# A change to a kernel

A Trainium2 kernel in Tile. Each change is traced through the code before it is run; then its result is given, and at the end why.

## The inputs

From the reference program:

~~~python
D_MODEL = 1024
BATCH = 1
SEQ = 256
DEPTH = 1
CHUNK = 64
Q_BLOCK = 128
MEM_LEN = 256
MEM_HEADS = 4
MEM_DIM = D_MODEL // MEM_HEADS
FOX_DIM = 64
FOX_W = D_MODEL // 4
FOX_HEADS = FOX_W // FOX_DIM
DIFF_QK_DIM = 32
DIFF_V_DIM = 2 * DIFF_QK_DIM
DIFF_W = D_MODEL // 4
DIFF_HEADS = DIFF_W // DIFF_V_DIM
HGRN_DIM = 128
HGRN_W = D_MODEL - FOX_W - DIFF_W
HGRN_HEADS = HGRN_W // HGRN_DIM
MIX_W = FOX_W + DIFF_W + HGRN_W
IN_SIZES = (FOX_W, FOX_W, FOX_W, FOX_HEADS, DIFF_W, DIFF_W, DIFF_W, HGRN_W, HGRN_W, HGRN_W, HGRN_W)
IN_W = sum(IN_SIZES)
N_EXPERTS = 16
N_GROUPS = 4
EXPERTS_PER_GROUP = N_EXPERTS // N_GROUPS
TOP_K = 2
EXPERT_FF = D_MODEL // 2
ALPHA = (2 * DEPTH) ** 0.25
BETA = (8 * DEPTH) ** -0.25
LN_EPS = 1e-5
kernel_name = 'hybrid_fox_diff_hgrn2_moe_encoder'
_drawn_inputs = setup_inputs
def setup_inputs(seed: int = 0) -> dict:
    key = jax.random.key(seed)
    ks = jax.random.split(key, 26)
    f32 = jnp.float32
    def nrm(k, shape, scale):
        return jax.random.normal(k, shape, f32) * scale
    d = D_MODEL
    return {
        'x': nrm(ks[0], (BATCH, SEQ, d), 1.0),
        'mem': nrm(ks[1], (BATCH, MEM_LEN, d), 1.0),
        'ln_in_g': 1.0 + nrm(ks[2], (d,), 0.02),
        'ln_in_b': nrm(ks[3], (d,), 0.02),
        'w_in': nrm(ks[4], (DEPTH, d, IN_W), d ** -0.5),
        'fox_fb': jax.random.uniform(ks[5], (DEPTH, FOX_HEADS), f32, 1.0, 3.0),
        'lam_q1': nrm(ks[6], (DEPTH, DIFF_QK_DIM), 0.1),
        'lam_k1': nrm(ks[7], (DEPTH, DIFF_QK_DIM), 0.1),
        'lam_q2': nrm(ks[8], (DEPTH, DIFF_QK_DIM), 0.1),
        'lam_k2': nrm(ks[9], (DEPTH, DIFF_QK_DIM), 0.1),
        'diff_norm_g': 1.0 + nrm(ks[10], (DEPTH, DIFF_V_DIM), 0.02),
        'hgrn_lb': nrm(ks[11], (DEPTH, HGRN_W), 0.1),
        'hgrn_norm_g': 1.0 + nrm(ks[12], (DEPTH, HGRN_DIM), 0.02),
        'w_out': nrm(ks[13], (DEPTH, MIX_W, d), BETA * MIX_W ** -0.5),
        'mem_wq': nrm(ks[14], (DEPTH, d, d), d ** -0.5),
        'mem_wk': nrm(ks[15], (DEPTH, d, d), d ** -0.5),
        'mem_wv': nrm(ks[16], (DEPTH, d, d), d ** -0.5),
        'mem_wo': nrm(ks[17], (DEPTH, d, d), BETA * d ** -0.5),
        'router_w': nrm(ks[18], (d, N_EXPERTS), d ** -0.5),
        'router_b': nrm(ks[19], (N_EXPERTS,), 0.01),
        'w1': nrm(ks[20], (DEPTH, N_EXPERTS, d, EXPERT_FF), d ** -0.5),
        'w3': nrm(ks[21], (DEPTH, N_EXPERTS, d, EXPERT_FF), d ** -0.5),
        'w2': nrm(ks[22], (DEPTH, N_EXPERTS, EXPERT_FF, d), BETA * EXPERT_FF ** -0.5),
        'ln_g': 1.0 + nrm(ks[23], (DEPTH, 3, d), 0.02),
        'ln_b': nrm(ks[24], (DEPTH, 3, d), 0.02),
    }
def setup_inputs(seed=0):
    import zlib
    import numpy as np
    out = dict(_drawn_inputs(seed))
    spreads = {}
    factors = {'lam_q1': 2.692,
     'lam_k1': 2.687,
     'lam_k2': 8.0,
     'diff_norm_g': 3.487,
     'hgrn_norm_g': 3.507}
    for name, (base, spread) in spreads.items():
        noise = np.random.default_rng([zlib.crc32(name.encode()), seed]).standard_normal(out[name].shape)
        drawn = base * np.exp(spread * noise) if base else spread * noise
        out[name] = jnp.asarray(drawn.astype(out[name].dtype))
    for name, factor in factors.items():
        out[name] = (out[name] * factor).astype(out[name].dtype)
    return out
~~~

## The kernel

This version passes the check below. Parts that the changes do not touch are left out, as marked.

~~~python
import math
from contextlib import ExitStack
import concourse.bass as bass
import concourse.tile as tile
from concourse import mybir
from concourse.masks import make_identity
from concourse._compat import with_exitstack
F32 = mybir.dt.float32
F32R = mybir.dt.float32r
BF = mybir.dt.bfloat16
I32 = mybir.dt.int32
AF = mybir.ActivationFunctionType
OP = mybir.AluOpType
AX = mybir.AxisListType
PSUM = bass.MemoryType.PSUM
P = 128
T = 256
D = 1024
KT = 8
NE = 16
FF = 512
CAP = 64
ALPHA = 2.0 ** 0.25
IALPHA = 1.0 / ALPHA
EPS = 1e-5
LAM_INIT = 0.2
NEG = -1e30
# ... lines 28 to 34 stand in the diff
    ctx: ExitStack,
    tc: tile.TileContext,
    x, mem, ln_in_g, ln_in_b, w_in, fox_fb, lam_q1, lam_k1, lam_q2, lam_k2,
    diff_norm_g, hgrn_norm_g, w_out, mem_wq, mem_wk, mem_wv, mem_wo,
    router_w, router_b, w1, w3, w2, ln_g, ln_b,
    out,
    dbg=None,
):
    nc = tc.nc
    V, S, G, TE = nc.vector, nc.scalar, nc.gpsimd, nc.tensor
    def tap(name, ap):
        if dbg is not None and name in dbg:
# ... lines 47 to 53 left out
    const = ctx.enter_context(tc.tile_pool(name="const", bufs=1))
    small = ctx.enter_context(tc.tile_pool(name="small", bufs=3))
    keep = ctx.enter_context(tc.tile_pool(name="keep", bufs=1))
    ringa = ctx.enter_context(tc.tile_pool(name="ringa", bufs=1))
    ps_ctx = ExitStack()
    pp_ = ps_ctx.enter_context(tc.tile_pool(name="pp", bufs=1, space=PSUM))
    pools = [None]
    ws = ctx.enter_context(tc.tile_pool(name="ws", bufs=1))
    xa = ctx.enter_context(tc.tile_pool(name="xa", bufs=1))
    mix_ctx = ExitStack()
    mix = mix_ctx.enter_context(tc.tile_pool(name="mix", bufs=1, side="right"))
    NA, NB_ = 3, 8
    cnt = [0]
    class Ring:
        def __init__(self, slots):
            self.slots, self.pos = slots, 0
        def next(self, n=SLOT):
            pool, tag, bufs = self.slots[self.pos % len(self.slots)]
            self.pos += 1
            cnt[0] += 1
            return pool.tile([P, n], F32, tag=tag, name=f"w_{cnt[0]}", bufs=bufs)
    class Slots:
# ... lines 76 to 79 left out
        def get(self, name):
# ... lines 81 to 83 left out
            cnt[0] += 1
            t = self.pool.tile(self.shape, self.dt, tag=tag, name=f"{name}_{cnt[0]}", bufs=1)
# ... lines 86 to 93 left out
        def put(self, t):
            self.free.append(self.held.pop(id(t))[0])
    b1 = Slots(pp_, "b1", 2, [P, 512])
    b2 = Slots(pp_, "b2", 2, [P, 1024])
    bj = Slots(pp_, "bj", 2, [P, 512])
    x4 = Slots(mix, "x4", 2, [P, 1024])
    ring = Ring([(ringa, f"wa{i}", 1) for i in range(NA)])
    def t8(tag, dt=F32):
        cnt[0] += 1
        return xa.tile([P, KT, T], dt, tag=f"t8{tag}", name=f"t8{tag}_{cnt[0]}", bufs=1)
    def sm(shape, name, dt=F32, bufs=3):
        cnt[0] += 1
        return small.tile(shape, dt, tag=f"sm_{'_'.join(map(str, shape))}_{dt}", name=f"{name}_{cnt[0]}", bufs=bufs)
# ... lines 107 to 115 stand in the diff
        nc.sync.dma_start(mt[:, tb, :], mem[tb * P:(tb + 1) * P, :])
    rows0 = []
    for i, a in enumerate((ln_in_g, ln_in_b)):
        rows0.append(x4.get(f"row{i}"))
        S.dma_start(rows0[i][0:1, :], a.unsqueeze(0))
    def load_w(src, c0, n, parts=1):
        t = ring.next()
        tv = t[:, :KT * n].rearrange("p (k n) -> p k n", k=KT)
        sv = src[:, c0:c0 + n].rearrange("(k p) n -> p k n", p=P)
        for i in range(parts):
            k = slice(i * KT // parts, (i + 1) * KT // parts)
            nc.sync.dma_start(tv[:, k, :], sv[:, k, :])
        return t, n
    S.preload_act_table_set("natural_log_exp_and_others")
    ident = const.tile([P, P], F32, tag="ident", name="ident")
    make_identity(nc, ident)
    epsc = const.tile([P, 2], F32, tag="epsc", name="epsc")
    G.memset(epsc[:, 0:1], EPS)
    G.memset(epsc[:, 1:2], EPS * IALPHA * IALPHA)
    gb0 = ws.tile([P, 2, D], F32, tag="act", name="gb0", bufs=1)
    for i in range(2):
        G.partition_broadcast(gb0[:, i, :], rows0[i][0:1, :])
        x4.put(rows0[i])
    def load_gb(ln, t):
        gb = t.rearrange("p (a d) -> p a d", a=2)
        for i, a in enumerate((ln_g, ln_b)):
            nc.sync.dma_start(gb[:, i, :], a[0, ln:ln + 1, :].to_broadcast([P, D]))
        return gb
    def rsqrt(dst, v, eps_ap, eps, n, beside=None):
        l = sm([P, n], "rs_l")
        S.activation(l, v, AF.Ln, bias=eps_ap)
        S.activation(dst, l, AF.Exp, scale=-0.5)
# ... lines 148 to 150 left out
        V.scalar_tensor_tensor(a, v, eps, dst, op0=OP.add, op1=OP.mult)
        V.tensor_mul(a, a, dst)
        V.tensor_scalar(a, a, -0.5, 1.5, op0=OP.mult, op1=OP.add)
        V.tensor_mul(dst, dst, a)
    def ln_rows(dst, z, st, gb, eps_i, eps, then=None):
        mv = sm([P, 2], "mv")
        V.bn_aggr(mv, st)
        r = sm([P, 1], "rstd")
        def first(half):
            c = slice(512 * half, 512 * half + 512)
            zc = z[half] if isinstance(z, list) else z[:, c]
            V.scalar_tensor_tensor(dst[:, c], zc, mv[:, 0:1], gb[:, 0, c], op0=OP.subtract, op1=OP.mult)
        rsqrt(r, mv[:, 1:2], epsc[:, eps_i:eps_i + 1], eps, 1, lambda: first(0))
        for half in range(2):
            c = slice(512 * half, 512 * half + 512)
            if half:
                first(1)
            V.scalar_tensor_tensor(dst[:, c], dst[:, c], r, gb[:, 1, c], op0=OP.mult, op1=OP.add)
# ... lines 169 to 171 left out
    def do_split(full, a):
        hi, lo = a
        S.copy(hi, full)
        V.tensor_sub(lo, full, hi.bitcast(F32))
    def to_T(src, tb, a=None, full=None, ps=b1):
        c0, c1 = tb * P, (tb + 1) * P
        pss = []
        for half in range(2):
            o = ps1("tr") if pools[0] else (yield from ps.need("tr"))
            for k in range(4):
                kt = 4 * half + k
                TE.transpose(o[:, k * P:(k + 1) * P], src[:, kt * P:(kt + 1) * P], ident)
            pss.append(o)
        yield
        for half, o in enumerate(pss):
# ... lines 187 to 190 left out
            elif half == 0:
                S.copy(full[:, k0:k1, c0:c1], i)
            else:
                V.tensor_copy(full[:, k0:k1, c0:c1], i)
            if not pools[0]:
                ps.put(o)
    def split_w(j, half):
        t, n = j.w
        if half == 0:
            cnt[0] += 1
            i = n_split[0] // 2 % 2
            j.ws = tuple(ws.tile([P, SLOT], F32R, tag=f"{tag}{i}", name=f"{tag}_{cnt[0]}", bufs=1) for tag in ("wh", "wl"))
        sl = slice(half * 4 * n, (half + 1) * 4 * n)
        S.copy(j.ws[0][:, sl], t[:, sl])
        on(f"wl.{j.key}.{half}", V).tensor_sub(j.ws[1][:, sl], t[:, sl], j.ws[0][:, sl].bitcast(F32))
    def parts(j):
        return tuple(a[:, :KT * j.n].rearrange("p (k n) -> p k n", k=KT) for a in j.ws)
    def proj_a(o, w, cb, a):
        wh, wl = w
        ah, al = a
        c = slice(cb * P, (cb + 1) * P)
        for kt in range(KT):
            TE.matmul(o, wh[:, kt, c], ah[:, kt, :], start=(kt == 0), stop=False)
            TE.matmul(o, wh[:, kt, c], al[:, kt, :], start=False, stop=False)
        for kt in range(KT):
            TE.matmul(o, wl[:, kt, c], ah[:, kt, :], start=False, stop=(kt == KT - 1))
    def proj_b(o, w, tb, a, part=range(KT), first=True, last=True):
        wh, wl = w
        ah, al = a
        c = slice(tb * P, (tb + 1) * P)
        for n, kt in enumerate(part):
            TE.matmul(o, ah[:, kt, c], wh[:, kt, :], start=(first and n == 0), stop=False)
            TE.matmul(o, al[:, kt, c], wh[:, kt, :], start=False, stop=False)
        for n, kt in enumerate(part):
            TE.matmul(o, ah[:, kt, c], wl[:, kt, :], start=False, stop=(last and n == len(part) - 1))
    PLACE = {}
    for eng, names in ((V, VECTOR), (S, SCALAR), (G, POOL)):
# ... lines 228 to 230 left out
    def copy(name, usual, dst, src):
        eng = on(name, usual)
        (eng.copy if eng is S else eng.tensor_copy)(dst, src)
# ... lines 234 to 236 left out
    class Halves:
        def __init__(self, lo, hi):
            self.t = lo, hi
        def __getitem__(self, i):
# ... lines 241 to 243 left out
            return self.t[k.start // 4][p, slice(k.start % 4, k.stop - k.start // 4 * 4), c]
    def act(dt=F32R):
        cnt[0] += 1
        return ws.tile([P, KT, T], dt, tag="act", name=f"act_{cnt[0]}", bufs=1)
    def act4(dt=F32R):
        cnt[0] += 1
        return ws.tile([P, 4, T], dt, tag="act4", name=f"act4_{cnt[0]}", bufs=2)
# ... lines 251 to 253 left out
        def __init__(self, name, src, c0, n, half, after=None):
# ... lines 255 to 270 left out
    def tick():
        todo = list(active)
        while todo:
            blocked, moved = [], False
            for g in todo:
                n = len(active)
                try:
                    if next(g) == WAIT:
                        blocked.append(g)
# ... lines 280 to 287 left out
    def run_half(half, beside=tick, first=False):
# ... lines 289 to 297 left out
        if half:
            j.after(j)
            done.add(j.name)
            n_run[0] += 1
    def run(n=1, extra=None, first=False):
        for _ in range(n):
# ... lines 304 to 313 left out
    def finish(g):
        for _ in g:
            pass
    def until(*names):
        while not all(n in done for n in names):
# ... lines 319 to 321 left out
    def job_a(name, src, c0, a, evac):
# ... lines 323 to 329 left out
        jobs.append(Job(name, src, c0, 256, half, after))
    def job_b(name, src, c0, a, evac):
# ... lines 332 to 338 left out
        jobs.append(Job(name, src, c0, 256, half, after))
    def to(name, eng, dst):
        return lambda ps: copy(name, eng, dst, ps)
# ... lines 342 to 344 left out
    memT = t8("D", F32R), t8("E", F32R)
# ... lines 346 to 351 left out
    dq = mix.tile([P, 2, T], F32, tag="dq", name="dq")
    dk = mix.tile([P, 2, T], F32, tag="dk", name="dk")
    dv = mix.tile([P, 2, 256], F32, tag="dv", name="dv")
    lf = mix.tile([P, 2, 4], F32, tag="lf", name="lf")
    h = keep.tile([P, 2, D], F32, tag="h", name="h")
# ... lines 357 to 363 left out
    def hf_chain(i, ps):
# ... lines 365 to 370 left out
        S.activation(e, e, AF.Exp, scale=-1.0)
        S.activation(e, e, AF.Ln, bias=1.0)
        yield
        V.scalar_tensor_tensor(l, psv, 0.0, e, op0=OP.min, op1=OP.subtract)
        V.scalar_tensor_tensor(e, psv, -1.0, l, op0=OP.mult, op1=OP.add)
# ... lines 376 to 378 left out
        V.tensor_tensor_scan(c.rearrange("p a t -> p (a t)"), ones_seg.rearrange("p a b -> p (a b)"),
                             l.rearrange("p a t -> p (a t)"), 0.0, op0=OP.mult, op1=OP.add)
        G.tensor_sub(hck[:, 2 * i:2 * i + 2, :], c, e)
        x4.put(t)
        done.add(f"hc{i}")
    def job_hf(i):
# ... lines 385 to 392 left out
        jobs.append(Job(f"hf{i}", w_in, 2052 + 256 * i, 256, half, after))
    def job_fv():
# ... lines 395 to 398 left out
        def after(j):
            for tb, ps in enumerate(j.pss):
                V.tensor_add(lf[:, tb, :], ps[:, 256:260], fb)
                copy("fv", V, fv[:, tb, :], ps[:, :256])
                bj.put(ps)
            fe = sm([P, 2, 4], "fe", bufs=1)
            S.activation(fe, lf, AF.Abs)
            S.activation(fe, fe, AF.Exp, scale=-1.0)
            S.activation(fe, fe, AF.Ln, bias=1.0)
            V.scalar_tensor_tensor(lf, lf, 0.0, fe, op0=OP.min, op1=OP.subtract)
        jobs.append(Job("fv", w_in, 512, 260, half, after))
    def job_hi(i):
        job_b(f"hi{i}", w_in, 2564 + 256 * i, hT,
              lambda ps: copy(f"hi{i}", V, hv()[:, :, 256 * i:256 * i + 256], ps))
# ... lines 413 to 422 left out
        S.activation(e, e, AF.Exp, scale=-1.0)
        S.activation(e, e, AF.Ln, bias=1.0)
        yield
        V.scalar_tensor_tensor(e, psv, 0.0, e, op0=OP.min, op1=OP.subtract)
# ... lines 427 to 446 left out
    sts = {}
    def res_mm(ln, j, i, tb, a):
        proj_b(j.ps[:, :256], parts(j), tb, a)
    def res_out(ln, j, i, tb, ps=None):
        c = slice(256 * i, 256 * i + 256)
        if (ln, tb) not in sts:
            sts[ln, tb] = const.tile([P, 4, 6], F32, tag=f"st{tb}", name=f"st{ln}{tb}")
# ... lines 454 to 467 left out
    yTs, h1T, at = [], [], []
# ... lines 469 to 502 left out
    for _ in range(WARM0):
# ... lines 504 to 510 left out
    def ln_in_chain(tb):
        st = sm([P, 2, 6], "st", bufs=2)
        for c in range(2):
            V.bn_stats(st[:, c, :], xz[:, tb, c * 512:(c + 1) * 512])
# ... lines 515 to 527 left out
    G.memset(rowU, 1.0)
    G.affine_select(out=rowU[:, 0, :], in_=rowU[:, 0, :], compare_op=OP.is_ge, fill=0.0,
                    base=0, pattern=[[1, P]], channel_multiplier=-1)
    rowG = mix.tile([P, 2, P], F32, tag="rowG", name="rowG")
    G.memset(rowG, 8.0)
    G.affine_select(out=rowG[:, 1, :], in_=rowG[:, 1, :], compare_op=OP.is_gt, fill=0.0,
                    base=0, pattern=[[-1, P]], channel_multiplier=1)
    foxm = mix.tile([P, 2, 2, P], BF, tag="foxm", name="foxm")
    G.memset(foxm, 0.0)
    for i in range(2):
        G.affine_select(out=foxm[:, i, 1, :], in_=foxm[:, i, 1, :], compare_op=OP.is_ge,
                        fill=NEG, base=0, pattern=[[-1, P]], channel_multiplier=1)
    dfm = mix.tile([P, 3, P], BF, tag="dfm", name="dfm")
    G.memset(dfm, 0.0)
    for i in (0, 2):
        G.memset(dfm[0:64, i, 64:128], NEG)
    LEVELS = [128, 64, 32, 16, 8, 4, 2]
    lmask = {}
    for B in LEVELS[2:]:
        hb = B // 2
        m = mix.tile([P, P // B, hb], BF, tag=f"lm{B}", name=f"lm{B}")
        G.memset(m, 1.0)
        G.affine_select(out=m, in_=m, compare_op=OP.is_ge, fill=0.0, base=0,
                        pattern=[[-B, P // B], [0, hb]], channel_multiplier=1)
        G.affine_select(out=m, in_=m, compare_op=OP.is_ge, fill=0.0, base=hb - 1,
# ... lines 553 to 555 left out
    G.memset(ones_seg, 1.0)
    G.memset(ones_seg[:, :, 0:1], 0.0)
    strict = const.tile([P, 2, P], BF, tag="strict", name="strict")
    G.memset(strict, 1.0)
    G.affine_select(out=strict[:, 0, :], in_=strict[:, 0, :], compare_op=OP.is_gt, fill=0.0,
                    base=0, pattern=[[1, P]], channel_multiplier=-1)
    iota1 = const.tile([P, CAP], F32, tag="iota1", name="iota1")
    G.iota(iota1, pattern=[[1, CAP]], base=1, channel_multiplier=0,
           allow_small_or_imprecise_dtypes=True)
    grp16 = const.tile([P, NE], F32, tag="grp16", name="grp16")
    G.iota(grp16, pattern=[[1, 4], [0, 4]], base=0, channel_multiplier=0,
           allow_small_or_imprecise_dtypes=True)
    iota16 = const.tile([P, NE], F32, tag="iota16", name="iota16")
    G.iota(iota16, pattern=[[1, NE]], base=0, channel_multiplier=0,
           allow_small_or_imprecise_dtypes=True)
    blk1 = mix.tile([P, P], F32, tag="blk1", name="blk1")
    G.memset(blk1, 0.0)
    for i in range(2):
        G.memset(blk1[64 * i:64 * i + 64, 64 * i:64 * i + 64], 1.0 / 64)
# ... lines 575 to 578 left out
    G.memset(hA[:, :1024], 0.0)
    def apply_level(sp, B):
# ... lines 581 to 583 left out
        if B >= 64:
            for b in range(P // B):
                r = slice(b * B, b * B + hB)
                copy(f"A{B}", V, o[r, :, b, :], i[r, :, b, :])
# ... lines 588 to 590 left out
    def level_chain(B):
# ... lines 592 to 595 left out
        if B <= 64:
            mid = cv[:, :, hB - 1:hB]
            on(f"K{B}", G).tensor_sub(xv[:, :, :hB], bc(mid, hB), kv[:, :, :hB])
            on(f"Q{B}", G).tensor_sub(xv[:, :, hB:], cv[:, :, hB:], bc(mid, hB))
            yield
            S.activation(X, X, AF.Exp)
        elif B == 128:
            G.tensor_sub(xv[:, :, :64], bc(cv[:, :, 63:64], 64), kv[:, :, :64])
# ... lines 604 to 606 left out
        else:
            s01 = sm([P, 4, 1], "s01", bufs=1)
            V.tensor_add(s01, cv[:, :, 63:64], cv[:, :, 127:128])
            G.tensor_sub(xv[:, :, :64], bc(s01, 64), kv[:, :, :64])
            G.tensor_sub(xv[:, :, 64:128], bc(cv[:, :, 127:128], 64), kv[:, :, 64:128])
            G.tensor_add(xv[:, :, 192:256], cv[:, :, 192:256], bc(cv[:, :, 191:192], 64))
# ... lines 613 to 624 left out
        else:
            for n in range(8):
                c = slice(n * P, (n + 1) * P)
# ... lines 628 to 631 left out
        if B == 256:
            copy("A01", S, A01, sp.rearrange("p (n t) -> p n t", n=4))
# ... lines 634 to 638 left out
    def diag_chain():
        sp = yield from b2.need("Sd")
        kf, qf = (a.rearrange("p a t -> p (a t)") for a in (hk(), hq()))
        for n in range(8):
            c = slice(n * P, (n + 1) * P)
# ... lines 644 to 649 left out
    def hgrn_chain():
# ... lines 651 to 661 left out
        for tb in range(2):
            for n in range(4):
                c = slice(n * P, (n + 1) * P)
# ... lines 665 to 673 left out
        S.activation(sq, po, AF.Square, scale=math.sqrt(1.0 / 128))
# ... lines 675 to 685 left out
        for n in range(8):
            TE.transpose(pt[:, n * P:(n + 1) * P], sq[:, n * P:(n + 1) * P], ident)
# ... lines 688 to 690 left out
        for tb in range(2):
            o = pt[:, tb * 512:tb * 512 + 512].rearrange("p (n t) -> p n t", n=4)
            hi, lo = (a[:, 4:8, tb * P:(tb + 1) * P] for a in yTs)
            S.activation(hi, o, AF.Copy, scale=vc[:, 0:1])
            V.scalar_tensor_tensor(lo, o, vc[:, 0:1], hi.bitcast(F32), op0=OP.mult, op1=OP.subtract)
            yield
        b2.put(pt)
    def y_ready():
        yield from until("hq0", "hq1", "hg0", "hg1", "hf0", "hf1", "hi0", "hi1", "dq", "dk", "dv", "fq", "fk", "fv")
        if not yTs:
            yTs.extend((t8("B", F32R), t8("C", F32R)))
    def softmax_rows(ps_view, dst_view, nh, scale, name):
        mx = sm([P, nh], name + "mx")
        V.reduce_max(mx, ps_view, axis=AX.X)
        nm = sm([P, nh], name + "nm")
        V.tensor_scalar_mul(nm, mx, -scale)
        se = sm([P, nh], name + "se")
        for i in range(nh):
            S.activation(dst_view[:, i], ps_view[:, i], AF.Exp, scale=scale,
                         bias=nm[:, i:i + 1], accum_out=se[:, i:i + 1])
        return se
    def fox_chain():
        yield from until("fv", "fq", "fk")
        L = mix.tile([P, 4, 3, P], F32, tag="w6", name="L", bufs=1)
        for hd in range(4):
            G.tensor_scalar(L[:, hd, 0:2, :], rowU, lf[:, 0, hd:hd + 1], None, op0=OP.mult)
            G.tensor_scalar(L[:, hd, 2, :], rowU[:, 0, :], lf[:, 1, hd:hd + 1], None, op0=OP.mult)
        yield
        yield
        fP = mix.tile([P, 1536], F32, tag="fP", name="fP", bufs=1)
        pvs = []
        for tb in range(2):
            psl = yield from b2.need("fl")
            ns = P * (tb + 1)
            tq = slice(tb * P, (tb + 1) * P)
            banks = [psl[:, par * 512:par * 512 + 2 * ns] for par in range(2)]
            for par in range(2):
                bv = banks[par]
                mrhs = foxm[:, :, 1, :] if tb == 0 else foxm.rearrange("p a b t -> p (a b t)")
                TE.matmul(bv if tb else bv.rearrange("p (a t) -> p a t", a=2), identb, mrhs,
                          start=True, stop=False)
            for pr in range(2):
                for par in range(2):
                    rows = slice(64 * par, 64 * par + 64)
                    TE.matmul(banks[par][:, pr * ns:(pr + 1) * ns], fq[rows, pr, tq], fk[rows, pr, :ns],
                              start=False, stop=False)
            for pr in range(2):
                for par in range(2):
                    hd = 2 * pr + par
                    o = banks[par][:, pr * ns:(pr + 1) * ns]
                    last = pr == 1
                    if tb == 0:
                        TE.matmul(o, L[:, hd, 0, :], rowG[:, 1, :], start=False, stop=last)
                    else:
                        TE.matmul(o[:, :P], L[:, hd, 1, :], rowG[:, 1, :], start=False, stop=False)
                        TE.matmul(o, L[:, hd, 2, :], rowG.rearrange("p a t -> p (a t)"),
                                  start=False, stop=last)
# ... lines 748 to 750 left out
            psv = psl.rearrange("p (a c) -> p a c", a=2)[:, :, :2 * ns].rearrange(
# ... lines 752 to 757 left out
            for hh in range(4):
                S.activation(pv[:, hh, :], psv[:, hh // 2, hh % 2, :], AF.Exp, scale=0.125,
                             bias=nm[:, hh:hh + 1], accum_out=se[:, hh:hh + 1])
            b2.put(psl)
            pvs.append((pv, se, ns))
# ... lines 763 to 768 left out
        PT = mix.tile([P, 1536], F32, tag="w6", name="PT", bufs=1)
        PT0 = PT[:, :1024].rearrange("p (h t) -> p h t", h=4)
        PT1 = PT[:, 1024:1536].rearrange("p (h t) -> p h t", h=4)
        for tb, sb in ((0, 0), (1, 0), (1, 1)):
            pt = yield from b1.need("fpt")
            for hh in range(4):
                TE.transpose(pt[:, hh * P:(hh + 1) * P], pvs[tb][0][:, hh, sb * P:(sb + 1) * P], ident)
            yield
            ptv = pt.rearrange("p (h t) -> p h t", h=4)
            copy(f"PT{tb}{sb}", V if sb else S, PT1 if sb else PT0[:, :, tb * P:(tb + 1) * P], ptv)
# ... lines 779 to 781 left out
        for pr in range(2):
            py = yield from b1.need("fy")
            for par in range(2):
                hd, hh = 2 * pr + par, 2 * par + pr
# ... lines 786 to 790 left out
            do_split(py[:, :T], [a[:, pr:pr + 1, :].rearrange("p a t -> p (a t)") for a in yTs])
# ... lines 792 to 794 left out
    def diff_prep():
# ... lines 796 to 800 left out
        V.reduce_sum(ls, lamv[:, 0:2, :], axis=AX.X)
        S.activation(ls, ls, AF.Exp)
        lam = mix.tile([P, 1], F32, tag="lam", name="lam")
        V.scalar_tensor_tensor(lam, ls[:, 0:1], LAM_INIT, ls[:, 1:2], op0=OP.add, op1=OP.subtract)
        dst["lam"], dst["g"] = lam, dg8
    de = Slots(mix, "de", 2, [P, 2, 384])
    dT_ = Slots(mix, "dT", 2, [P, 384])
    dy_ = Slots(mix, "dy", 2, [P, 1024])
    def diff_chain(hd):
        j, hj = hd // 2, hd % 2
        e = yield from de.need("e")
        psl = yield from b2.need("dl")
# ... lines 813 to 826 stand in the diff
        mx = sm([P, 2, 2], "dmx")
        for tb in range(2):
            V.reduce_max(mx[:, :, tb], psv[:, :, cs[tb]], axis=AX.X)
        V.tensor_scalar_mul(mx, mx, -DSC)
        se = sm([P, 2, 2], "dse")
        for tb in range(2):
            for m in range(2):
                S.activation(e[:, m, cs[tb]], psv[:, m, cs[tb]], AF.Exp, scale=DSC,
                             bias=mx[:, m, tb:tb + 1], accum_out=se[:, m, tb:tb + 1])
        b2.put(psl)
        yield
        V.reciprocal(se, se)
        V.tensor_scalar(se[:, 1, :], se[:, 1, :], dst["lam"], None, op0=OP.mult)
        for tb in range(2):
            V.tensor_scalar(e[:, 1, cs[tb]], e[:, 1, cs[tb]], se[:, 1, tb:tb + 1], None, op0=OP.mult)
        for tb in range(2):
            V.scalar_tensor_tensor(e[:, 0, cs[tb]], e[:, 0, cs[tb]], se[:, 0, tb:tb + 1], e[:, 1, cs[tb]],
                                   op0=OP.mult, op1=OP.subtract)
        yield
        pt = yield from b1.need("dpt")
        for q, c0 in enumerate((0, 128, 256)):
            TE.transpose(pt[:, q * P:(q + 1) * P], e[:, 0, c0:c0 + P], ident)
# ... lines 849 to 851 left out
        copy(f"dT{hd}", S, dT, pt[:, :384])
# ... lines 853 to 856 left out
        rows = slice(64 * hj, 64 * hj + 64)
        o = dyp[rows, :T]
# ... lines 859 to 863 left out
        if hj == 0:
# ... lines 865 to 867 left out
        copy(f"dy{hd}", S, dst[j][rows, :T], o)
        b1.put(dyp)
        if hj == 0:
# ... lines 871 to 881 left out
        S.activation(rs, rs, AF.Exp, scale=-0.5)
# ... lines 883 to 885 left out
        V.tensor_scalar(s2, s2, -0.5, 1.5, op0=OP.mult, op1=OP.add)
        V.tensor_mul(rs, rs, s2)
        V.scalar_tensor_tensor(y, y, dst["g"], rs, op0=OP.mult, op1=OP.mult)
# ... lines 889 to 892 left out
    def diffs():
        yield from until("dq", "dk")
# ... lines 895 to 904 left out
    rb_pool = ctx.enter_context(tc.tile_pool(name="ringb", bufs=1, side="right"))
    ering = Ring([(rb_pool, f"wb{i}", 1) for i in range(NB_ - 1)])
    gb1 = load_gb(0, rb_pool.tile([P, 2048], F32, tag=f"wb{NB_ - 1}", name="gb1", bufs=1))
    PIECES = {(NE - 1, 4): 2, (NE - 1, 5): 4}
    def load_chunk(e, i, r=None):
        tv = (r or ering).next(2048).rearrange("p (k n) -> p k n", k=4)
# ... lines 911 to 920 left out
    for pr in range(NE // 2):
        echunks += [(2 * pr + ee, i) for ee in range(2) for i in range(4)]
        echunks += [(2 * pr + ee, 4 + i) for i in range(2) for ee in range(2)]
    n_chunk = [0]
    experts = [[[None] * 6 for _ in range(2)] for _ in range(NE // 2)]
    def expert_chunks(n):
        for _ in range(min(n, len(echunks) - n_chunk[0])):
# ... lines 928 to 930 left out
    def expert_ahead(pr):
        expert_chunks(12 * (pr + 1) - n_chunk[0])
# ... lines 933 to 939 left out
    def ln1_chain(tb):
        yield from ln_rows(h[:, tb, :], xz[:, tb, :], sts[0, tb], gb1, 1, EPSA)
# ... lines 942 to 949 left out
    def mem_chain(hd):
        psl = yield from b2.need("ml")
        qT = hold["qT"]
        for tb in range(2):
            for kk in range(2):
                TE.matmul(psl[:, tb * 256:(tb + 1) * 256], qT[:, 2 * hd + kk, tb * P:(tb + 1) * P],
# ... lines 956 to 958 left out
        se = softmax_rows(psl[:, :512].rearrange("p (b s) -> p b s", b=2), pv, 2, 1.0 / 16, "m")
        b2.put(psl)
# ... lines 961 to 965 left out
        for sb in range(2):
            for tb in range(2):
                TE.transpose(pt[:, sb * T + tb * P:sb * T + (tb + 1) * P], pv[:, tb, sb * P:(sb + 1) * P], ident)
        yield
        copy(f"pT{hd}", S if hd % 2 else V, pT, pt.rearrange("p (s t) -> p s t", s=2))
# ... lines 971 to 975 left out
        for dd in range(2):
            d = 2 * hd + dd
            for sb in range(2):
                TE.matmul(pa[:, dd * T:(dd + 1) * T], hold["mv"][:, sb, d * P:(d + 1) * P],
# ... lines 980 to 986 left out
    ering.slots += [(rb_pool, f"wb{NB_ - 1}", 1)] + [(xa, f"t8{t}", 1) for t in "DE"]
    mem = [mem_chain(hd) for hd in range(4)]
    def go(*heads):
# ... lines 990 to 995 left out
    for hd in range(3):
        run_half(0, nothing)
        go(hd, hd)
        run_half(1, nothing)
        if hd:
            go(hd - 1)
        go(hd, hd)
# ... lines 1003 to 1010 left out
    def part(n, hd):
        for tb in range(2):
            proj_b(js[n].ps[:, tb * 256:(tb + 1) * 256], parts(js[n]), tb, at, range(2 * hd, 2 * hd + 2),
                   hd == 0 and tb == 0, hd == 3 and tb == 1)
    go(0, 3, 1, 3)
    part(0, 0)
    go(2, 2)
    part(0, 1)
    go(3, 3)
    splits_ahead(2 * i + 4)
    part(0, 2)
    go(3, 3)
    part(1, 0)
    part(1, 1)
    part(0, 3)
    finish(mem[2])
    finish(mem[3])
    ering.slots += [(xa, f"t8{t}", 1) for t in "FB"]
    expert_chunks(NB_ + 4 - n_chunk[0])
    splits_ahead(2 * i + 6)
    for tb in range(2):
        res_out(1, js[0], 0, tb, js[0].ps[:, tb * 256:(tb + 1) * 256])
    part(1, 2)
    part(1, 3)
    splits_ahead(2 * i + 8)
    for tb in range(2):
# ... lines 1037 to 1049 left out
    pgT = const.tile([P, 2, P], F32R, tag="pgT", name="pgT")
    poh = const.tile([P, 2, 2 * P], F32R, tag="poh", name="poh")
    gs8 = const.tile([P, 2, 8], F32, tag="gs8", name="gs8")
    V.memset(gs8, NEG)
    pp = pp_.tile([P, 1024], F32, tag="b20", name="pos", bufs=1)
    lgs = [pp_.tile([P, 1024], F32, tag="b21", name="lg", bufs=1)]
    def logits(tb, kts):
        lg = lgs[tb][:, :NE]
        for kt in kts:
            TE.matmul(lg, h2T[:, kt, tb * P:(tb + 1) * P], rw[:, kt, :], start=(kt == 0), stop=(kt == KT - 1))
    def route(tb):
        z = sm([P, NE], "z")
        S.activation(z, lgs[tb][:, :NE], AF.Exp, scale=-1.0)
# ... lines 1063 to 1068 left out
        biased = sm([P, 4, 4], "biased", bufs=2)
# ... lines 1070 to 1072 left out
        s6 = sm([P, 4, 6], "s6", bufs=2)
# ... lines 1074 to 1092 left out
        V.tensor_scalar(pen, grp16, f8[:, 0:1], NEG, op0=OP.not_equal, op1=OP.mult)
# ... lines 1094 to 1098 left out
        V.tensor_scalar(se, iota16, f8[:, 0:1], None, op0=OP.is_equal)
        yield
        V.scalar_tensor_tensor(se, iota16, f8[:, 1:2], se, op0=OP.is_equal, op1=OP.add)
# ... lines 1102 to 1107 left out
        yield
        V.scalar_tensor_tensor(pos[:, tb, :], o, 1.0, selb[:, tb, :], op0=OP.add, op1=OP.mult)
        yield
    def gates(tb):
        oh = sm([P, NE], "oh")
        V.tensor_mul(oh, selb[:, tb, :], scores[:, tb, :])
        gsum = sm([P, 1], "gsum")
        V.reduce_sum(gsum, oh, axis=AX.X)
        V.reciprocal(gsum, gsum)
        V.tensor_scalar(gate[:, tb, :], oh, gsum, IALPHA, op0=OP.mult, op1=OP.mult)
    h2p = [None, None]
    def one_hot(q, tb):
# ... lines 1120 to 1131 stand in the diff
            kt = 4 * half + k
            TE.transpose(ps[:, k * P:(k + 1) * P], h[:, tb, kt * P:(kt + 1) * P], ident)
        S.copy(h2T[:, 4 * half:4 * half + 4, tb * P:(tb + 1) * P], ps.rearrange("p (k t) -> p k t", k=4))
        b1.put(ps)
    def warm(n):
        for _ in range(n):
            TE.matmul(wm[:, :P], ident, ident, start=True, stop=True)
    def z_mm(n, tb):
        j = js[n]
        j.ps = (bj if tb else b1).get("z")
        res_mm(1, j, 2 + n, tb, at)
    def z_out(n, tb):
# ... lines 1144 to 1150 left out
    l = ln_rows(h[:, 0, :], xz[:, 0, :], sts[1, 0], gb2, 1, EPSA)
# ... lines 1152 to 1155 left out
    ering.slots += ring.slots + [(ws, f"wl{i}", 1) for i in range(2)]
    expert_chunks(NA + 2)
    ering.slots += [(xa, "t8A", 1), (xa, "t8C", 1)]
    tr_half(0, 0)
    tr_half(0, 1)
    logits(0, range(KT))
    z_out(1, 1)
    wm = bj.get("wm")
    lgs.append(bj.get("lg"))
    warm(WARM[0])
    r0, r1 = route(0), route(1)
    l = ln_rows(h[:, 1, :], xz[:, 1, :], sts[1, 1], gb2, 1, EPSA)
    next(l)
    next(r0)
    h2p[0] = ws.tile([P, 2, D], F32R, tag="act", name="h2hi", bufs=1)
# ... lines 1171 to 1177 left out
    logits(1, range(4, KT))
    warm(WARM[4])
    S.copy(h2p[0][:, 0, :], h[:, 0, :])
    h2p[1] = keep.tile([P, 2, D], F32R, tag="xz", name="h2lo")
    G.tensor_sub(h2p[1][:, 0, :], h[:, 0, :], h2p[0][:, 0, :].bitcast(F32))
    for _ in range(LEAD):
        next(r0)
    next(r1)
    S.copy(h2p[0][:, 1, :], h[:, 1, :])
    G.tensor_sub(h2p[1][:, 1, :], h[:, 1, :], h2p[0][:, 1, :].bitcast(F32))
    for _ in r0:
        next(r1)
    bj.put(wm)
# ... lines 1191 to 1210 stand in the diff
    cmax = sm([P, 1], "cmax")
    V.reduce_max(cmax, pc, axis=AX.X)
    cmaxi = const.tile([P, 1], I32, tag="cmaxi", name="cmaxi")
    V.tensor_copy(cmaxi, cmax)
    preload(SILU)
    expert_chunks(2)
    man_ctx.close()
    ps_ctx.close()
# ... lines 1219 to 1231 stand in the diff
        for tb in range(2):
            TE.transpose(gt[:, tb * P:(tb + 1) * P], p[:, tb], ident)
        for tb in range(2):
            TE.matmul(gt[:, 2 * P:2 * P + 2], p[:, tb], gate[:, tb, 2 * pr:2 * pr + 2], start=(tb == 0), stop=(tb == 1))
        V.tensor_copy(pgT, gt[:, :2 * P].rearrange("p (b t) -> p b t", b=2))
        for ee in range(2):
            r = slice(64 * ee, 64 * ee + 64)
            V.tensor_copy(gsl[r, pr:pr + 1], gt[r, 2 * P + ee:2 * P + ee + 1])
    def stage1(pr, ee, we, beside=()):
        hp = []
        beside = list(beside)
        for wi in range(2):
            hps = ps1(f"h{wi}")
            for kt in range(KT):
                for half in range(2):
                    TE.matmul(hps[64 * half:64 * half + 64, :256], xg4[:, kt, (2 * (pr % 2) + ee) * CAP:(2 * (pr % 2) + ee + 1) * CAP],
                              we[2 * wi + kt // 4][:, kt % 4, half * 256:half * 256 + 256],
                              start=(kt == 0), stop=(kt == KT - 1))
                if kt % 4 == 3 and beside:
                    beside.pop(0)()
            hp.append(hps)
        hid = pk[:, ee]
        S.activation(hid, hp[0][:, :256], AF.Silu)
        V.tensor_mul(hid, hid, hp[1][:, :256])
    def hid_T(ee):
        hid = pk[:, ee]
        hps = ps1("hidT")
        for c in range(2):
            TE.transpose(hps[:, c * P:(c + 1) * P], hid[:, c * P:(c + 1) * P], ident)
        hidT = pk[:, 2 + ee].rearrange("p (c f s) -> p c f s", c=2, f=2)
        S.copy(hidT, hps[:, :2 * P].rearrange("p (c f s) -> p c f s", c=2, f=2))
        return hidT
    def stage2(half, hidTs, wss, yp, kts=range(4)):
        for kt in kts:
            for ee in range(2):
                TE.matmul(yp[64 * ee:64 * ee + 64, :], hidTs[ee][:, kt % 2, kt // 2, :],
                          wss[ee][4 + half][:, kt, :], start=(kt == 0), stop=(kt == 3))
    def split_y(pr, yp):
# ... lines 1270 to 1286 stand in the diff
        hx = hx.rearrange("p (k t) -> p k t", k=KT)
        hid2 = hid2.rearrange("p (a b c) -> p a b c", a=2, b=2)
        wr = Ring(slots[2:])
        for tb in range(2):
            finish(to_T(h2p[0][:, tb, :].bitcast(F32), tb, full=hx))
            for half in range(2):
                ps = ps1("otr")
                for k in range(4):
                    kt = 4 * half + k
                    TE.transpose(ps[:, k * P:(k + 1) * P], h2p[1][:, tb, kt * P:(kt + 1) * P].bitcast(F32), ident)
                o = hx[:, 4 * half:4 * half + 4, tb * P:(tb + 1) * P]
                V.tensor_add(o, o, ps.rearrange("p (k t) -> p k t", k=4))
        go = scores
        V.tensor_scalar(go, pos, float(CAP), None, op0=OP.is_gt)
        V.tensor_mul(go, go, gate)
        for e in range(NE):
            for wi in range(2):
                we = [load_chunk(e, 2 * wi + i, wr) for i in range(2)]
                for tb in range(2):
                    hps = ps1(f"oh{wi}")
                    for kt in range(KT):
                        TE.matmul(hps, hx[:, kt, tb * P:(tb + 1) * P], we[kt // 4][:, kt % 4, :],
                                  start=(kt == 0), stop=(kt == KT - 1))
# ... lines 1310 to 1316 stand in the diff
                    TE.transpose(tp[:, c * P:(c + 1) * P], hid2[:, 0, tb, c * P:(c + 1) * P], ident)
                V.tensor_copy(hid2[:, 1, tb], tp)
# ... lines 1319 to 1335 stand in the diff
            combine(1)
        hidTs.append(hid_T(1))
        by_slots(pr)
        if pr % 2:
            for tb in range(2):
                one_hot(pr // 2 + 1, tb)
        yp = ps1("y")
        stage2(0, hidTs, wss, yp)
        split_y(pr, yp)
        if pr % 2:
            gather()
        yield
        yp = ps1("y")
# ... lines 1349 to 1382 stand in the diff
    with tc.manual_schedule():
        for pr in range(LAST):
            expert_ahead(pr + 1)
            p = pair(pr)
            if pr == LAST - 1:
                next(p)
            else:
                finish(p)
        n = len(ering.slots)
        rest = [ering.slots[(ering.pos + i) % n] for i in range(n - 14)]
        gb3, rows = (rest[i][0].tile([P, 2048], F32, tag=rest[i][1], name=f"gb3{i}", bufs=rest[i][2])
                     for i in range(2))
        gb3 = gb3.rearrange("p (a d) -> p a d", a=2)
        for i, a in enumerate((ln_g, ln_b)):
            nc.sync.dma_start(rows[0:1, i * D:(i + 1) * D], a[0, 2:3, :])
            G.partition_broadcast(gb3[:, i, :], rows[0:1, i * D:(i + 1) * D])
    with tc.If(rv > CAP):
        overflow(rest[1:])
    with tc.manual_schedule():
        finish(p)
        sts = last_pair()
        preload(LOGEXP)
        mv = sm([P, 2, 2], "mv")
        for tb in range(2):
            V.bn_aggr(mv[:, tb, :], sts[tb])
# ... lines 1408 to 1414 stand in the diff
        def second(tb, half):
            o, z, g, b, d = blk(tb, half)
            V.scalar_tensor_tensor(o, o, r[:, tb:tb + 1], b, op0=OP.mult, op1=OP.add)
            nc.sync.dma_start(d, o)
        rsqrt(r, mv[:, :, 1], epsc[:, 1:2], EPSA, 2, lambda: first(0, 0))
        nmr = sm([P, 1], "nmr")
        V.scalar_tensor_tensor(nmr, mv[:, 1, 0:1], -1.0, r[:, 1:2], op0=OP.mult, op1=OP.mult)
        o, z, g, b, d = blk(1, 1)
        S.activation(o, z, AF.Identity, scale=r[:, 1:2], bias=nmr)
        G.tensor_mul(o, o, g)
        G.tensor_add(o, o, b)
        second(0, 0)
        first(0, 1)
        second(0, 1)
        first(1, 0)
        second(1, 0)
        nc.sync.dma_start(d, o)
_INS = ['x', 'mem', 'ln_in_g', 'ln_in_b', 'w_in', 'fox_fb', 'lam_q1', 'lam_k1', 'lam_q2', 'lam_k2',
        'diff_norm_g', 'hgrn_norm_g', 'w_out', 'mem_wq', 'mem_wk', 'mem_wv', 'mem_wo',
        'router_w', 'router_b', 'w1', 'w3', 'w2', 'ln_g', 'ln_b']
_OUTS = [((1, 256, 1024), 'float32')]
def kernel(**inputs):
    import numpy as _np
    import concourse.bacc as _bacc
    import concourse.tile as _tile
    from concourse import mybir as _mybir
    from concourse.bass_utils import run_bass_kernel_spmd as _run
    nc = _bacc.Bacc("TRN2", target_bir_lowering=False, num_devices=1)
    arrays, args = {}, []
    for name in _INS:
        a = _np.ascontiguousarray(inputs[name])
        arrays[f"in_{name}_dram"] = a
        args.append(nc.dram_tensor(f"in_{name}_dram", a.shape, _mybir.dt.from_np(a.dtype), kind="ExternalInput").ap())
    for i, (shape, dtype) in enumerate(_OUTS):
        dt = _mybir.dt.from_np(_np.dtype(dtype))
        args.append(nc.dram_tensor(f"out_{i}_dram", shape, dt, kind="ExternalOutput").ap())
# ... lines 1451 to 1455 left out
~~~

## The check

Each version is built for the chip and then run in the instruction-level simulator with its race detector on. The run must end, and the outputs must be finite and agree with the reference within bounds. A version can fail by a data race, a semaphore race, a deadlock, NaN or inf, wrong values, a read of memory that it has not written, or a refusal by the build. The simulator fills memory that was never written with NaN and refuses most reads of bytes that still belong to an earlier tile. Tile gives a tile its slot at its first write; tiles of one tag take their slots in the order in which the code first writes them, while other ready work may be reordered; a deadlock over slots is found when the kernel is built.

## Change 1, to the kernel above

~~~diff
--- before.py
+++ after.py
@@ -28,7 +28,7 @@
 SLOT = 8 * 260
 VECTOR = ""
 SCALAR = ""
-WARM0 = 8
+WARM0 = 5
 POOL = "wl.mo2.1 wl.mo3.1"
 @with_exitstack
 def encoder_kernel(
@@ -107,9 +107,6 @@
     def ps1(name):
         cnt[0] += 1
         return pools[0].tile([P, 512], F32, tag="p1", name=f"{name}_{cnt[0]}", bufs=4)
-    def psq(name, i):
-        cnt[0] += 1
-        return pools[0].tile([P, 512], F32, tag=f"q{i}", name=f"{name}_{cnt[0]}", bufs=1)
     xz = keep.tile([P, 2, D], F32, tag="xz", name="xz")
     mt = t8("A").rearrange("p k t -> p (k t)").rearrange("p (b c) -> p b c", b=2)
     for tb in range(2):
@@ -813,14 +810,13 @@
         for m in range(2):
             TE.matmul(psl[:, m * 512:m * 512 + 384], identb, dfm.rearrange("p a t -> p (a t)"),
                       start=True, stop=False)
-        for m in range(2):
-            i = 2 * hj + m
-            rows = slice(32 * i, 32 * i + 32)
-            bv = psl[:, m * 512:m * 512 + 384]
-            TE.matmul(bv[:, 0:128], dq[rows, j, 0:128], dk[rows, j, 0:128],
-                      start=False, stop=False, tile_position=(32 * i, 0))
-            TE.matmul(bv[:, 128:384], dq[rows, j, 128:256], dk[rows, j, :],
-                      start=False, stop=True, tile_position=(32 * i, 0))
+        for tb in range(2):
+            for m in range(2):
+                i = 2 * hj + m
+                rows = slice(32 * i, 32 * i + 32)
+                bv = psl[:, m * 512 + 128 * tb:m * 512 + 128 + 256 * tb]
+                TE.matmul(bv, dq[rows, j, tb * P:(tb + 1) * P], dk[rows, j, :P * (tb + 1)],
+                          start=False, stop=(tb == 1), tile_position=(32 * i, 0))
         yield
         psv = psl.rearrange("p (m c) -> p m c", m=2)
         cs = (slice(0, 128), slice(128, 384))
@@ -1120,12 +1116,13 @@
         V.tensor_tensor(poh[:, tb].rearrange("p (e c) -> p e c", e=4),
                         iota1.unsqueeze(1).to_broadcast([P, 4, CAP]),
                         bc(pos[:, tb, 4 * q:4 * q + 4].unsqueeze(2), CAP), op=OP.is_equal)
-    def gather_mm(tb, xgs):
-        for kt in range(KT):
-            for i in range(2):
-                TE.matmul(xgs[kt // 2][:, kt % 2 * 256:(kt % 2 + 1) * 256], h2p[i][:, tb, kt * P:(kt + 1) * P],
-                          poh[:, tb], start=(tb == 0 and kt % 2 == 0 and i == 0),
-                          stop=(tb == 1 and kt % 2 == 1 and i == 1))
+    def gather_mm(i, xg, tbs=range(2)):
+        for tb in tbs:
+            for k in range(2):
+                for part in range(2):
+                    TE.matmul(xg[:, k * 256:(k + 1) * 256], h2p[part][:, tb, (2 * i + k) * P:(2 * i + k + 1) * P],
+                              poh[:, tb], start=(tb == 0 and k == 0 and part == 0),
+                              stop=(tb == 1 and k == 1 and part == 1))
     def tr_half(tb, half):
         ps = b1.get("tr")
         for k in range(4):
@@ -1191,20 +1188,22 @@
     bj.put(lgs[1])
     xgs0 = [b1.get("xg"), b1.get("xg"), bj.get("xg"), bj.get("xg")]
     one_hot(0, 0)
-    gather_mm(0, xgs0)
+    for i in range(4):
+        gather_mm(i, xgs0[i], [0])
     finish(r1)
     one_hot(0, 1)
-    gather_mm(1, xgs0)
+    for i in range(4):
+        gather_mm(i, xgs0[i], [1])
     for tb in range(2):
         gates(tb)
     tap("h2", h)
     tap("scores", scores)
     tap("gate", gate)
     xg4 = ws.tile([P, KT, 2 * P], F32, tag="wh0", name="xg4", bufs=1)
-    def gather_out(xgs):
-        for i in range(4):
-            (S.copy, V.tensor_copy)[i % 2](xg4[:, 2 * i:2 * i + 2, :], xgs[i].rearrange("p (k t) -> p k t", k=2))
-    gather_out(xgs0)
+    def gather_out(i, xg):
+        (S.copy, V.tensor_copy)[i % 2](xg4[:, 2 * i:2 * i + 2, :], xg.rearrange("p (k t) -> p k t", k=2))
+    for i in range(4):
+        gather_out(i, xgs0[i])
     pc = pp[:, 2 * NE:3 * NE]
     TE.matmul(pc, strict[:, 1, :], selb[:, 0, :], start=True, stop=False)
     TE.matmul(pc, strict[:, 1, :], selb[:, 1, :], start=False, stop=True)
@@ -1219,13 +1218,21 @@
     pools[0] = ctx.enter_context(tc.tile_pool(name="p8", bufs=1, space=PSUM, reuse_waits="tile"))
     yhl = ws.tile([P, 2, 512], F32R, tag="act4", name="yhl", bufs=2)
     pk = ws.tile([P, 4, 256], F32, tag="act4", name="pk", bufs=2)
-    ering.slots.append((ws, "wh1", 1))
+    ering.slots += [(ws, "wh1", 1), (keep, "h", 1)]
+    acc = [[pools[0].tile([P, 512], F32, tag=f"acc{tb}{half}", name=f"acc{tb}{half}") for half in range(2)] for tb in range(2)]
+    def begin_acc():
+        idr = yhl[:, 0, :P]
+        S.copy(idr, ident)
+        for tb in range(2):
+            for half in range(2):
+                for i in range(2):
+                    TE.matmul(acc[tb][half], idr, h2p[i][:, tb, half * 512:half * 512 + 512], start=(i == 0), stop=False)
     gsl = const.tile([P, NE // 2], F32, tag="gsl", name="gsl")
     def gather():
-        xgs = [psq("xg", i) for i in range(4)]
-        for tb in range(2):
-            gather_mm(tb, xgs)
-        gather_out(xgs)
+        for i in range(4):
+            xg = ps1("xg")
+            gather_mm(i, xg)
+            gather_out(i, xg)
     def by_slots(pr):
         gt = ps1("gt")
         p = poh[:, :, pr % 2 * P:(pr % 2 + 1) * P].bitcast(F32)
@@ -1270,17 +1277,10 @@
         S.activation(yhl[:, 0], yp, AF.Copy, scale=gsl[:, pr:pr + 1])
         V.scalar_tensor_tensor(yhl[:, 1], yp, gsl[:, pr:pr + 1], yhl[:, 0].bitcast(F32),
                                op0=OP.mult, op1=OP.subtract)
-    def combine(half):
-        c = slice(half * 512, half * 512 + 512)
-        for tb in range(2):
-            o = psq("cp", 2 * half + tb)
-            for i in range(2):
-                TE.matmul(o, pgT[:, tb, :], yhl[:, i], start=(i == 0), stop=(i == 1))
-            V.tensor_add(h[:, tb, c], o, h[:, tb, c])
-    def combine_last():
+    def combine(half, last=False):
         for i in range(2):
             for tb in range(2):
-                TE.matmul(cps[tb][1], pgT[:, tb, :], yhl[:, i], start=False, stop=(i == 1))
+                TE.matmul(acc[tb][half], pgT[:, tb, :], yhl[:, i], start=False, stop=(last and i == 1))
     def overflow(slots):
         hx, hid2 = (slots[i][0].tile([P, 2048], F32, tag=slots[i][1], name=f"ov{i}", bufs=slots[i][2])
                     for i in range(2))
@@ -1310,7 +1310,8 @@
                     if wi == 0:
                         S.activation(hid2[:, 0, tb], hps, AF.Silu)
                     else:
-                        V.tensor_mul(hid2[:, 0, tb], hid2[:, 0, tb], hps)
+                        V.scalar_tensor_tensor(hid2[:, 0, tb], hps, go[:, tb, e:e + 1], hid2[:, 0, tb],
+                                               op0=OP.mult, op1=OP.mult)
             for tb in range(2):
                 tp = ps1("ohT")
                 for c in range(4):
@@ -1319,17 +1320,15 @@
             we = [load_chunk(e, 4 + i, wr) for i in range(2)]
             for tb in range(2):
                 for half in range(2):
-                    c = slice(half * 512, half * 512 + 512)
-                    yp = ps1("oy")
                     for kt in range(4):
-                        TE.matmul(yp, hid2[:, 1, tb, kt * P:(kt + 1) * P], we[half][:, kt, :],
-                                  start=(kt == 0), stop=(kt == 3))
-                    V.scalar_tensor_tensor(h[:, tb, c], yp, go[:, tb, e:e + 1], h[:, tb, c],
-                                           op0=OP.mult, op1=OP.add)
+                        TE.matmul(acc[tb][half], hid2[:, 1, tb, kt * P:(kt + 1) * P], we[half][:, kt, :],
+                                  start=False, stop=False)
     LAST = NE // 2 - 1
     def pair(pr):
         wss = experts[pr]
         stage1(pr, 0, wss[0])
+        if pr == 0:
+            begin_acc()
         stage1(pr, 1, wss[1])
         hidTs = [hid_T(0)]
         if pr:
@@ -1349,34 +1348,26 @@
         stage2(1, hidTs, wss, yp)
         combine(0)
         split_y(pr, yp)
-    cps = [[None, None], [None, None]]
     def last_pair():
         wss = experts[LAST]
-        def to_psum(tb, half):
-            def f():
-                cps[tb][half] = psq("cp", 2 * half + tb)
-                TE.matmul(cps[tb][half], ident, h[:, tb, half * 512:half * 512 + 512], start=True, stop=False)
-            return f
         stage1(LAST, 0, wss[0], (lambda: combine(1),))
         hidTs = [hid_T(0)]
-        stage1(LAST, 1, wss[1], (to_psum(0, 1), to_psum(1, 1)))
+        stage1(LAST, 1, wss[1])
         by_slots(LAST)
         hidTs.append(hid_T(1))
         sts = [sm([P, 2, 6], "st", bufs=2) for _ in range(2)]
         def stats(half):
             for tb in range(2):
-                V.bn_stats(sts[tb][:, half, :], cps[tb][half])
+                V.bn_stats(sts[tb][:, half, :], acc[tb][half])
         y0, y1 = ps1("y"), ps1("y")
         stage2(0, hidTs, wss, y0)
         split_y(LAST, y0)
         stage2(1, hidTs, wss, y1, range(1))
-        combine(0)
-        for tb in range(2):
-            cps[tb][0] = h[:, tb, :512]
+        combine(0, True)
         stats(0)
         stage2(1, hidTs, wss, y1, range(1, 4))
         split_y(LAST, y1)
-        combine_last()
+        combine(1, True)
         stats(1)
         return sts
     rv = nc.values_load(cmaxi[0:1, 0:1], min_val=0, max_val=T)
@@ -1408,7 +1399,7 @@
         r = sm([P, 2], "rstd")
         def blk(tb, half):
             c = slice(512 * half, 512 * half + 512)
-            return h[:, tb, c], cps[tb][half], gb3[:, 0, c], gb3[:, 1, c], out[tb * P:(tb + 1) * P, c]
+            return h[:, tb, c], acc[tb][half], gb3[:, 0, c], gb3[:, 1, c], out[tb * P:(tb + 1) * P, c]
         def first(tb, half):
             o, z, g, b, _ = blk(tb, half)
             V.scalar_tensor_tensor(o, z, mv[:, tb, 0:1], g, op0=OP.subtract, op1=OP.mult)
~~~

### Trace

Step 1. The hunks in order.
- `WARM0` 8→5: fewer warm-up trips.
- `psq` removed: PSUM tags q0..q3 disappear.
- `diff_chain`: QK matmuls now loop tb, then m, over `psl` columns m*512+[0,128) and m*512+[128,384).
- `gather_mm`/`gather_out`: now one xg tile per call; the first gather uses `xgs0[i]` with `[0]`, then `[1]`.
- `ering.slots` gains `(keep, "h", 1)` beside wh1. Four `acc` PSUM tiles appear, and `begin_acc` seeds them from `h2p`.
- `gather` takes xg from tag p1.
- `combine(half, last)` accumulates into `acc`; `combine_last` and `cps` are gone.
- `overflow` folds `go` into hid2 and accumulates into `acc`.
- `pair(0)` calls `begin_acc`. `last_pair` takes stats from `acc`. `blk` returns `h` as destination and `acc` as source.

Step 2. Diff chain. For m=0: tb=0 writes columns 0:128 and tb=1 writes 128:384. For m=1: 512:640 and 640:896. The dk widths are 128 and 256, which match. The mask matmul `start=True` covers all 384 columns of each bank first, so its bits are set and both products add. Does the new order put different row tiles in one bank? Row tile 32*(2*hj) writes only bank m=0 and row tile 32*(2*hj+1) only bank m=1, in either order. The pairing of row tile with bank is unchanged, and closes here.

Step 3. First gather. For xgs0[0], tb=0, k=0, part=0 has start; k=1 is without start. The start cleared the whole 2 KiB bank's bits, so k=1, columns 256:512, overwrites first and then adds. tb=1 adds to both and stops at k=1, part=1. Column block (2*i+k)*P for i=3, k=1 is 896:1024, the end of D. The destination is `xg4[:, 2*i:2*i+2, :]`, the same kt pair. Right.

Step 4. PSUM space in p8. Tag p1 has 4 buffers of 512 F32, one bank each: 4 banks. The `acc` tiles use 4 tags with pool bufs=1: 4 banks. The sum is 8. In `gather`, four xg tiles pass through p1, and each is evacuated by `gather_out` directly after its matmuls. None needs a later tile to be released. In `last_pair`, y0, y1 and the stage1 tiles rotate in turn; y1 is written after y0, with no new p1 tile between them. The banks suffice.

Step 5. `begin_acc`. `idr = yhl[:, 0, :P]` is written by `S.copy` before the matmuls read it. `split_y` later overwrites `yhl` and is ordered after those reads by dependencies. `h2p[0]` and `h2p[1]` are both F32R and hold h as hi plus lo. The first has start, the second does not, so acc = h. Each `acc` tile is alone in its bank, so no other start clears its bits. `combine` adds with start=False. It is called in pair 0 for half 0, after `begin_acc`, which sits between the two stage1 calls. Seeding comes before adding.

Step 6. `combine(1)` of pair pr runs in pair pr+1 before `by_slots(pr+1)` replaces pgT and before `split_y` replaces yhl. For pair 6 it runs in `last_pair` inside stage1. The order is kept, and the last pair uses `last=True` for each half. The values add up.

Step 7. Overflow. `hid2 = hps * go * silu` matches the earlier scaling of y by go, since the second projection is linear and go is per row. The two operands are one PSUM tensor and one SBUF tensor plus a [P,1] scalar, so only one tensor input comes from PSUM. The matmuls are plain F32 into open accumulations without start, so they add.

Step 8. The new ring slot. `h` was created as `h = keep.tile([P, 2, D], F32, tag="h", name="h")` in a pool with bufs=1. A chunk is `next(2048)` F32, 8192 bytes per partition, the same as h. Size is therefore no problem. Is `h` dead once `ering.slots += [(ws, "wh1", 1), (keep, "h", 1)]` has run? The residual reads have moved to `h2p` and `acc`, and `overflow` no longer touches h. But the last section's `blk` returns `h[:, tb, c]` as `o`. `first` writes it, `second` reads and writes it, and `nc.sync.dma_start(d, o)` reads it. No line between the append and `blk` rebinds the name h; that whole section is printed, apart from unchanged code that is itself shown. These are accesses to the original tile.

Step 9. Does a chunk really take that slot? Slot list: 7 (wb0..wb6) + wb7 + t8D, t8E = 10; + t8F, t8B = 12; + 3 ring slots + wl0, wl1 = 17; + t8A, t8C = 19; + wh1 = 20; + h = 21, with h at index 20. Chunks loaded by then: `NB_ + 4` = 12, then `NA + 2` = 5, giving 17, then 2, giving 19, if the left-out lines load none. `expert_ahead(1)` asks for 12*2 = 24 before `pair(0)`, so chunks 19..23 are taken. Position 20 % 21 = 20 is `(keep, "h", 1)`. Even if left-out lines shifted this count, 16*6 = 96 chunks pass through, and far more than 21 remain after the append. Index 20 is met on any count, again at positions 41, 62 and 83.

Step 10. What orders it? The chunk's first write, a weight DMA, must get the only slot of tag "h". Tile frees a slot by a release that depends on all accessors of the tile, and the accessors of h include the final layer norm writes and the output DMAs. Those writes read `acc`, `mv` and `r`, which need every pair's `combine`. Chunk 20 is a first-layer weight of pair 1 (echunks 12..23), read by its stage1 (or stage2) matmuls. Thus: chunk 20 waits for h's release; the release waits for the final norm; the final norm waits for pair 1; pair 1 waits for chunk 20. The `tc.If` between them does not break this, since the final section lies after it.

Step 11. Could the scheduler let the old h be written after the slot changed hands? Only a new tile() for h would give a second slot claim, and none exists. No reordering of ready work helps, because the chunk is never ready. The extra length of `rest` (21 - 14 = 7 slots) is secondary: pos 96 % 21 = 12 gives indices 12..18, which leaves out index 20 and the last 14 chunks.

Step 12. Weighing. Gather, diff logits, bank count, accumulation and overflow arithmetic all hold. The one fault is lending the slot of `h` to the weight ring while `blk` still writes the same tile at the end. It is certain on every schedule and is met when slots are assigned at build, before any wrong data can arise. The forecast is a slot deadlock.

Verdict before the run: it deadlocks (chance of passing: 5 in 100).

### Result

The version deadlocked.

~~~text
DeadlockException: Deadlock detected!
Tile w_332_3259 (needed by I-3260, InstDMACopy from kernel.py::914) is waiting for a slot of tag 'h' of pool 'keep' (bufs=1); all of that tag's slots are held by h_115.
If the tiles on a line above must be live at the same time, raise bufs= for their tag or give some of them another tag.
  line 1442, in kernel: with _tile.TileContext(nc) as tc:
~~~

## Trying a fix

Steps 8 to 10 found this fault. The message's `w_332_3259` is a weight chunk whose first write is I-3260, a DMA. It waits for the one slot of tag 'h' in pool 'keep' (bufs=1). The holder, `h_115`, is kept live by `blk`. A repair must give `blk` its own later tile.

~~~diff
--- before.py
+++ after.py
@@ -1398,7 +1398,8 @@
             V.bn_aggr(mv[:, tb, :], sts[tb])
         r = sm([P, 2], "rstd")
+        ho = keep.tile([P, 2, D], F32, tag="h", name="ho")
         def blk(tb, half):
             c = slice(512 * half, 512 * half + 512)
-            return h[:, tb, c], acc[tb][half], gb3[:, 0, c], gb3[:, 1, c], out[tb * P:(tb + 1) * P, c]
+            return ho[:, tb, c], acc[tb][half], gb3[:, 0, c], gb3[:, 1, c], out[tb * P:(tb + 1) * P, c]
         def first(tb, half):
             o, z, g, b, _ = blk(tb, half)
~~~

The accesses of `h_115` now end before chunk 20 starts, so chunk 20 can take the slot. By the ring count, positions 20, 41, 62 and 83 use it, and chunk 83 is last read in pair 6, before `ho` is first written. Each quarter of `ho` is written before it is read, and SBUF space does not grow. The remaining risk is a fault that the deadlock hid, most likely in the open `acc` groups across the `tc.If`. That risk looks small. Chance of passing: 87 in 100.

The patched version passed the check.

The run confirms that the build now ends and the outputs agree, though the patched version was not run on a chip. The patch cures the fault: `ho` is a later tile of the same tag, and the change is kept whole. Positions 20 to 83 in the forecast rest on the trace's count over left-out lines. The result does not show whether `overflow` ran, so its hunk is not proven. No other printed place needs the repair. The sentence "A repair must give `blk` its own later tile" is too strong: leaving `(keep, "h", 1)` out of the ring would also remove the cycle, but would take back that part of the change.

## Why change 1 failed

The rule that decides the case: the one slot of a tag passes to a new tile only after the last access to the tile that holds it. The message gives the waiting tile and the holder of the slot; the last access is read from the code. Here that last access is the output DMA of the final section, which reads what the final norm writes. The norm reads `acc`, and `acc` is complete only when every pair has been combined, so the ring's chunk and the norm waited for each other.

The build stops while it orders the instructions, so no program exists.

Before the change `h` was not in the ring, which protected the same `blk` lines.

The trace in hindsight. Steps 8 to 10 decided it. The recount holds: 21 slots, 19 chunks taken before the pairs, 24 asked for by `expert_ahead(1)`, 96 chunks in all, 21 - 14 = 7 slots in `rest`.

Step 10 is false in "Chunk 20 is a first-layer weight of pair 1". Entries 12 to 19 are the first-layer chunks and entry 20 is `(2, 4)`, a second-layer chunk that `stage2` reads. The cycle is the same.

The count of 19 in step 9 rested on left-out lines loading no other chunk, which it said. The message settles that a chunk claims the slot of `h`, but does not print its index. The bank count and the diff logits stand unchanged in the patched version, which passed. The overflow arithmetic stands there too, but the result does not show whether that branch ran.

To carry over. When a change lends a kept tile's only slot to a rotating ring, search the rest of the kernel for any later access through the old name, scratch and output destinations included, and test whether that access depends on the data the ring will load.
